# A change to a kernel

A Trainium2 kernel in raw Bass for eight cores. Each change is traced through the code before it is run; then its result is given, and at the end why.

## The inputs

From the reference program:

~~~python
D_MODEL = 2048
BATCH = 4
SEQ = 2048
DEPTH = 1
MLA_HEADS = 8
MLA_NOPE = 128
MLA_ROPE = 64
MLA_QK = MLA_NOPE + MLA_ROPE
MLA_V = 128
Q_LORA = 512
KV_LORA = 256
ROPE_THETA = 10000.0
Q_BLOCK = 128
ML_HEADS = 8
ML_DQK = 128
ML_DV = 128
ML_CONV = 4
ML_CHUNK = 64
F_BIAS_LO = 3.0
F_BIAS_HI = 6.0
MLA_W = MLA_HEADS * MLA_V
ML_W = ML_HEADS * ML_DV
N_GROUPS = 4
EXP_PER_GROUP = 8
N_EXPERTS = N_GROUPS * EXP_PER_GROUP
TOP_K = 2
D_FF_EXPERT = 512
EPS = 1e-6
IN_SIZES = (Q_LORA, KV_LORA, MLA_ROPE, 2 * ML_HEADS * ML_DQK, ML_HEADS * ML_DV, ML_W, ML_HEADS, ML_HEADS, D_MODEL, D_MODEL)
IN_COLS = Q_LORA + KV_LORA + MLA_ROPE + 2 * ML_HEADS * ML_DQK + ML_HEADS * ML_DV + ML_W + 2 * ML_HEADS + 2 * D_MODEL
def setup_inputs(seed: int = 0) -> dict:
    key = jax.random.key(seed)
    ks = jax.random.split(key, 32)
    L = DEPTH
    f32 = jnp.float32
    def nrm(k, shape, fan_in):
        return jax.random.normal(k, shape, f32) * (fan_in ** -0.5)
    def gain(k, shape):
        return 1.0 + 0.02 * jax.random.normal(k, shape, f32)
    def bias(k, shape, s=0.01):
        return s * jax.random.normal(k, shape, f32)
    f_bias = jnp.linspace(F_BIAS_LO, F_BIAS_HI, ML_HEADS, dtype=f32)
    b_mlstm_gates = jnp.stack([bias(ks[13], (L, ML_HEADS), 0.1), f_bias[None, :] + bias(ks[14], (L, ML_HEADS), 0.1)], axis=1)
    positions = jnp.arange(SEQ, dtype=jnp.int32)[None, :] + jax.random.randint(ks[2], (BATCH, 1), 0, 1024, dtype=jnp.int32)
    return {
        "x": jax.random.normal(ks[0], (BATCH, SEQ, D_MODEL), f32),
        "c": jax.random.normal(ks[1], (BATCH, D_MODEL), f32),
        "positions": positions,
        "w_ada": nrm(ks[3], (L, D_MODEL, 6 * D_MODEL), D_MODEL),
        "b_ada": bias(ks[4], (L, 6 * D_MODEL), 0.02),
        "norm_mix_g": gain(ks[5], (L, D_MODEL)),
        "w_in": nrm(ks[6], (L, D_MODEL, IN_COLS), D_MODEL),
        "q_a_norm_g": gain(ks[7], (L, Q_LORA)),
        "w_uq": nrm(ks[8], (L, Q_LORA, MLA_HEADS * MLA_QK), Q_LORA),
        "kv_a_norm_g": gain(ks[9], (L, KV_LORA)),
        "w_ukv": nrm(ks[10], (L, KV_LORA, MLA_HEADS * (MLA_NOPE + MLA_V)), KV_LORA),
        "q_norm_g": gain(ks[11], (L, MLA_QK)),
        "k_norm_g": gain(ks[12], (L, MLA_QK)),
        "conv_w": nrm(ks[15], (L, ML_CONV, 2 * ML_HEADS * ML_DQK), ML_CONV),
        "conv_b": bias(ks[16], (L, 2 * ML_HEADS * ML_DQK)),
        "b_mlstm_gates": b_mlstm_gates,
        "mlstm_norm_g": gain(ks[17], (L, ML_W)),
        "w_proj_a": nrm(ks[18], (L, MLA_W, D_MODEL), MLA_W),
        "w_proj_b": nrm(ks[19], (L, ML_W, D_MODEL), ML_W),
        "w_out": nrm(ks[20], (L, D_MODEL, D_MODEL), D_MODEL),
        "norm_ffn_g": gain(ks[21], (L, D_MODEL)),
        "w_group": nrm(ks[22], (L, D_MODEL, N_GROUPS), D_MODEL),
        "b_group": bias(ks[23], (L, N_GROUPS)),
        "w_router": nrm(ks[24], (L, D_MODEL, N_EXPERTS), D_MODEL),
        "b_router": bias(ks[25], (L, N_EXPERTS)),
        "w_gate_e": nrm(ks[26], (L, N_EXPERTS, D_MODEL, D_FF_EXPERT), D_MODEL),
        "w_up_e": nrm(ks[27], (L, N_EXPERTS, D_MODEL, D_FF_EXPERT), D_MODEL),
        "w_down_e": nrm(ks[28], (L, N_EXPERTS, D_FF_EXPERT, D_MODEL), D_FF_EXPERT),
    }
~~~

## The kernel

This version passes the check below. Parts that the changes do not touch are left out, as marked.

~~~python
import math
import numpy as np
from collections import Counter
from contextlib import ExitStack
import concourse.bass as bass
import concourse.mybir as mybir
from concourse.bass_utils import run_bass_kernel_spmd
from concourse.alu_op_type import AluOpType as ALU
dt = mybir.dt
AF = mybir.ActivationFunctionType
AX = mybir.AxisListType.X
F32 = dt.float32
BF16 = dt.bfloat16
I32 = dt.int32
D = 2048
S = 2048
NB = 4
T = 1024
KC = 16
H = 8
EPS = 1e-6
N_EXP = 32
CAP = 256
N_UNIT = 7
NBLK = 2 * N_EXP + 2 * N_UNIT
NOWHERE = 4095
DFF = 512
C_G, C_CQ, C_CKV, C_KPE, C_KPES, C_I = 0, 4096, 4608, 4864, 4928, 4992
# ... lines 29 to 35 left out
class Room:
    def __init__(self, big, end, top=0):
        self.big, self.end, self.top = big, end, top
    def get(self, n, dtype, parts=128, shape=None):
        at = self.top
        self.top = at + (n * SIZE[dtype] + 63) // 64 * 64
        assert self.top <= self.end, (self.top, self.end)
        v = self.big[0:parts, at // 2:(at + n * SIZE[dtype]) // 2]
        if dtype != BF16:
            v = v.bitcast(dtype)
        if shape is not None:
            names = " ".join("d%d" % i for i in range(len(shape)))
            v = v.rearrange("p (%s) -> p %s" % (names, names), **{"d%d" % i: int(s) for i, s in enumerate(shape)})
        return v
# ... lines 50 to 52 left out
def build(seen):
    nc = bass.Bass("TRN2", target_bir_lowering=False)
    def din(name, shape, d=F32):
# ... lines 56 to 58 left out
    cT_d = din("cT", [128, KC])
# ... lines 60 to 64 left out
    w_ada = din("w_ada", [24, 128, KC * 512])
    b_ada = din("b_ada", [1, 6 * D])
    w_in = din("w_in", [D, NCOL2])
    w_head = din("w_head", [H, 4, 128, KC * 128])
    w_pack = din("w_pack", [H, 128, 1536])
    w_pab = din("w_pab", [1024, 2 * D])
# ... lines 71 to 73 left out
    w_ge = din("w_gate_e", [N_EXP * 512, 2048])
    w_ue = din("w_up_e", [N_EXP * 512, 2048])
    w_de = din("w_down_e", [N_EXP * 512, 2048])
    rec_d = din("rec", [128, 64], I32)
    out_d = nc.dram_tensor("D_out", [T, D], F32, kind="ExternalOutput").ap()
    wb_d = [nc.dram_tensor("D_bf_" + k, [N_EXP * 128, 8192], BF16, kind="Internal").ap() for k in ("gate", "up", "down")]
    xs_d = nc.dram_tensor("D_xs", [T, D], BF16, kind="Internal").ap()
    slot_d = nc.dram_tensor("D_slot", [128 * NBLK, 4], I32, kind="Internal").ap()
    tab_d = nc.dram_tensor("D_tab", [3, H, T], F32, kind="Internal").ap()
    gt_d = nc.dram_tensor("D_gt", [1, 2 * D], F32, kind="Internal").ap()
    def kview(w, c0, c1):
        return w.rearrange("(kc p) n -> p kc n", p=128)[:, :, c0:c1]
    stack = ExitStack()
    with stack:
# ... lines 88 to 96 left out
        def I(name, *point, by=1):
            count[name] += by
            if point:
                assert (name, point) not in stood, (name, point)
                stood[name, point] = count[name]
            return sem(name), by
        def J(name, *point):
            return I(name, *point, by=16)
        def W(name, *point):
            return sem(name), (1 if seen is None else seen[name, point])
# ... lines 107 to 109 left out
        A = Room(big, SBUF_BYTES)
# ... lines 111 to 132 left out
        cond = A.get(KC, BF16)
        small = Room(big, A.top + 512, A.top)
        A.top += 512
        wgate = A.get(KC * 16, BF16, shape=[KC, 16])
        ada_top = A.top
        cT = A.get(KC, F32)
        wada = [A.get(KC * 512, BF16, shape=[KC, 512]) for _ in range(2)]
        rowb = [A.get(512, F32, parts=1) for _ in range(2)]
        badab = [A.get(512, F32, parts=1) for _ in range(2)]
        A.top = ada_top
        gsc_a = A.get(KC, F32)
        gsc_m = A.get(KC, F32)
        moe_top = A.top
        hT = A.get(KC * T, BF16, shape=[KC, T])
        base_top = A.top
        hmT = A.get(H * T, BF16, shape=[H, T])
        oaT = A.get(H * T, BF16, shape=[H, T])
        r1_top = A.top
        state = A.get(H * 256, F32, shape=[H, 256])
        state_b = A.get(H * 256, BF16, shape=[H, 256])
# ... lines 153 to 157 left out
        qhalo = A.get(H * 3, F32, shape=[H, 3])
        khalo = A.get(H * 3, F32, shape=[H, 3])
# ... lines 160 to 209 left out
        def ada_pe(pe):
# ... lines 211 to 215 left out
            for n in range(9):
                if n < 8:
                    b = take(pe)
                    pe.wait_ge(*W("wada%d" % (n % 2), n))
                    for kc in range(KC):
                        i = pe.matmul(bank(b, parts=1), cond[:, kc:kc + 1], wada[n % 2][:, kc, :], start=(kc == 0), stop=(kc == KC - 1))
# ... lines 222 to 235 left out
            if n >= 2:
                v.wait_ge(*W("pe_ada", "col", n - 2))
            v.tensor_tensor(rowb[n % 2], bank(pe_bank["ada", n], parts=1), badab[n % 2], ALU.add).then_inc(*I("v_ada", "row", n))
        def ada_end_dve(v):
            v.wait_ge(*W("pe_ada", "col", 7))
            v.tensor_copy(modT[:, 0:32], bank(MODPS)[:, 0:32]).then_inc(*I("v_ada", "modT"))
            v.wait_ge(*W("v_ada", "modT"))
            v.scalar_tensor_tensor(gsc_a, modT[:, 16:32], 1.0, smallp[:, SP_GMIX:SP_GMIX + 16], ALU.add, ALU.mult).then_inc(*I("v_ada", "end"))
        later_top = SBUF_BYTES - 4096 - 28672
        A.top = later_top
        wada_l = [x.rearrange("p h t -> p (h t)").rearrange("p (k n) -> p k n", n=512) for x in (oaT, hmT)] + [A.get(KC * 512, BF16, shape=[KC, 512])]
        rowb_l = [A.get(512, F32, parts=1) for _ in range(3)]
        badab_l = [A.get(512, F32, parts=1) for _ in range(3)]
        cosC = A.get(T, BF16, parts=64)
        sinC = A.get(T, BF16, parts=64)
        def later_pool(g, n):
            m = n % 3
            if n >= 11:
                later_gate_pool(g, n - 3)
            if n == 10:
                g.wait_ge(*W("pe_ada", "col", 7))
            g.dma_start(out=wada_l[m].rearrange("p (a k) n -> p a (k n)", a=4), in_=w_ada[n].rearrange("p (a n) -> p a n", a=4)).then_inc(*J("wadl%d" % m, n))
            g.dma_start(out=badab_l[m], in_=b_ada[0:1, n * 512:(n + 1) * 512]).then_inc(*J("badl%d" % m, n))
        def later_gate_pool(g, n):
            g.wait_ge(*W("v_adl", "row", n))
            if 8 <= n < 12 or 20 <= n < 24:
                gg = n - 8 if n < 12 else n - 16
                g.dma_start(out=gt_d[0:1, gg * 512:(gg + 1) * 512], in_=rowb_l[n % 3]).then_inc(*J("gt%d" % (n % 3), n))
        def later_end_pool(g):
            for n in (21, 22, 23):
                later_gate_pool(g, n)
        GATES = ("gt0", 21), ("gt1", 22), ("gt2", 23)
        def later_pe(pe, n):
            later_mm_pe(pe, n)
            later_col_pe(pe, n - 1)
        def later_dve(v, n):
            later_col_dve(v, n - 1)
            later_row_dve(v, n)
        def later_mm_pe(pe, n):
            b = take(pe)
            pe.wait_ge(*W("wadl%d" % (n % 3), n))
            for kc in range(KC):
                i = pe.matmul(bank(b, parts=1), cond[:, kc:kc + 1], wada_l[n % 3][:, kc, :], start=(kc == 0), stop=(kc == KC - 1))
            i.then_inc(*I("pe_adl", "mm", n))
            emptied[b] = ("v_adl", "row", n)
            pe_bank["adl", n] = b
        def later_col_pe(pe, n):
            if 12 <= n < 20:
                b = take(pe)
                pe.wait_ge(*W("v_adl", "row", n))
                for j in range(4):
                    i = pe.matmul(bank(b)[:, j:j + 1], rowb_l[n % 3][0:1, j * 128:(j + 1) * 128], ones_f[0:1, 0:1])
                i.then_inc(*I("pe_adl", "col", n))
                emptied[b] = ("v_adl", "col", n)
                pe_bank["adl", "col", n] = b
        def later_row_dve(v, n):
            v.wait_ge(*W("pe_adl", "mm", n))
            v.wait_ge(*W("badl%d" % (n % 3), n))
            if 12 <= n - 3 < 20:
                v.wait_ge(*W("pe_adl", "col", n - 3))
            elif n >= 11:
                v.wait_ge(*W("gt%d" % (n % 3), n - 3))
            v.tensor_tensor(rowb_l[n % 3], bank(pe_bank["adl", n], parts=1), badab_l[n % 3], ALU.add).then_inc(*I("v_adl", "row", n))
        def later_col_dve(v, n):
            if 12 <= n < 20:
                v.wait_ge(*W("pe_adl", "col", n))
                v.tensor_copy(modT[:, 4 * n:4 * n + 4], bank(pe_bank["adl", "col", n])[:, 0:4]).then_inc(*I("v_adl", "col", n))
# ... lines 303 to 309 stand in the diff
                src = (w_ge, w_ue, w_de)[k][e * 512:(e + 1) * 512, :]
                dst = wb_d[k][e * 128:(e + 1) * 128, :].rearrange("p (a n) -> (p a) n", a=4)
                g.dma_start(out=dst, in_=src).then_inc(*J("conv", i))
        def zeros_pool(g):
            g.memset(state, 0.0).then_inc(*I("g_init"))
            g.memset(state_b, 0.0).then_inc(*I("g_init"))
            g.memset(carry, 0.0).then_inc(*I("g_init", "zeros"))
            g.memset(tabs, NOWHERE).then_inc(*I("g_init", "nowhere"))
            g.wait_ge(*W("g_init", "nowhere"))
            g.dma_start(out=slot_d.rearrange("(p b) c -> p (b c)", p=128), in_=tabs.rearrange("p b c -> p (b c)")).then_inc(*J("nowhere", "all"))
        A.top = work_top
        posi = A.get(2 * T, I32, parts=64)
        ang = A.get(2 * T, F32, parts=64)
        ry = A.get(2 * T, F32, parts=64)
        rkf = A.get(2 * T, F32, parts=64)
        rki = A.get(2 * T, I32, parts=64)
        rwr = A.get(2 * T, F32, parts=64)
        rsf = A.get(2 * T, F32, parts=64)
        def rope_sp(sp):
            sp.dma_start(out=posi, in_=pos_d.to_broadcast([64, 2 * T])).then_inc(*J("posi", "all"))
        def rope_dve(v, part):
            if part == 0:
                v.wait_ge(*W("posi", "all"))
                v.tensor_copy(ang, posi).then_inc(*I("v_rope", "ang0"))
                v.wait_ge(*W("v_rope", "ang0"))
                v.tensor_scalar(ang, ang, invf[0:64, :], None, ALU.mult).then_inc(*I("v_rope", "ang"))
            for name, shift in ((("sin", 0.0),) if part == 0 else (("cos", math.pi / 2),)):
                if part:
                    v.wait_ge(*W("a_rope", "sin"))
                v.wait_ge(*W("v_rope", "ang"))
                v.tensor_scalar(ry, ang, shift, None, ALU.add).then_inc(*I("v_rope", name, 0))
                v.wait_ge(*W("v_rope", name, 0))
                v.tensor_scalar(rkf, ry, 1.0 / (2 * math.pi), None, ALU.mult).then_inc(*I("v_rope", name, 1))
                v.wait_ge(*W("v_rope", name, 1))
                v.tensor_copy(rki, rkf).then_inc(*I("v_rope", name, 2))
                v.wait_ge(*W("v_rope", name, 2))
                v.tensor_copy(rkf, rki).then_inc(*I("v_rope", name, 3))
                for k, c in enumerate((6.28125, 1.9350051879882812e-3, 3.0199160695e-7)):
                    v.wait_ge(*W("v_rope", name, 3 + k))
                    v.scalar_tensor_tensor(ry, rkf, -c, ry, ALU.mult, ALU.add).then_inc(*I("v_rope", name, 4 + k))
                v.wait_ge(*W("v_rope", name, 6))
                v.tensor_scalar(rwr, ry, math.pi, -2 * math.pi, ALU.is_gt, ALU.mult).then_inc(*I("v_rope", name, 7))
                v.wait_ge(*W("v_rope", name, 7))
                v.tensor_tensor(ry, ry, rwr, ALU.add).then_inc(*I("v_rope", name, 8))
                v.wait_ge(*W("v_rope", name, 8))
                v.tensor_scalar(rwr, ry, -math.pi, 2 * math.pi, ALU.is_lt, ALU.mult).then_inc(*I("v_rope", name, 9))
                v.wait_ge(*W("v_rope", name, 9))
                v.tensor_tensor(ry, ry, rwr, ALU.add).then_inc(*I("v_rope", name, 10))
                v.wait_ge(*W("v_rope", name, 10))
                v.tensor_scalar(ry, ry, 3.1415925, -3.1415925, ALU.min, ALU.max).then_inc(*I("v_rope", name, 11))
            if part == 1:
                v.tensor_scalar(sinC, rsf[:, 0:T], sgn[0:64, :], None, ALU.mult).then_inc(*I("v_rope"))
                v.tensor_scalar(sinO, rsf[:, T:2 * T], sgn[0:64, :], None, ALU.mult).then_inc(*I("v_rope", "end"))
        def rope_act(a):
            a.wait_ge(*W("v_rope", "sin", 11))
            a.activation(rsf, ry, AF.Sin).then_inc(*I("a_rope", "sin"))
            a.wait_ge(*W("v_rope", "cos", 11))
            a.activation(cosC, ry[:, 0:T], AF.Sin).then_inc(*I("a_rope"))
            a.activation(cosO, ry[:, T:2 * T], AF.Sin).then_inc(*I("a_rope", "end"))
        A.top = work_top
        nx = [A.get(D, F32) for _ in range(3)]
        nxs = [A.get(D, BF16) for _ in range(2)]
        norm_end = A.top
        nssq = [small.get(1, F32) for _ in range(2)]
        nrstd = [small.get(1, F32) for _ in range(2)]
        def norm_sp(sp, tag, src):
            for tb in range(8):
                if tb >= 3:
                    sp.wait_ge(*W("a_" + tag, "xs", tb - 3))
                sp.dma_start(out=nx[tb % 3], in_=src[tb * 128:(tb + 1) * 128, :]).then_inc(*J("nx%d" % (tb % 3), tag, tb))
# ... lines 380 to 393 left out
        def norm_pe(pe, tag, pieces):
            for tb in range(8):
                pe.wait_ge(*W("a_" + tag, "xs", tb))
                for half in range(2):
# ... lines 398 to 402 left out
                    emptied[b] = ("v_" + tag, "hT", tb, half)
# ... lines 404 to 406 left out
        def norm_dve(v, tag, pieces):
# ... lines 408 to 411 left out
            for tb in range(8):
                if tb + 1 < 8:
                    rstd(tb + 1)
                for half in range(2):
                    v.wait_ge(*W("pe_" + tag, "tr", tb, half))
                    pb = bank(pe_bank[tag, tb, half], BF16)
                    for j in range(8):
                        kc = half * 8 + j
                        i = v.tensor_scalar(hT[:, kc, tb * 128:(tb + 1) * 128], pb[:, j * 128:(j + 1) * 128],
                                            gsc_a[:, kc:kc + 1], sh_a[:, kc:kc + 1], ALU.mult, ALU.add)
                        i.then_inc(*I("v_" + tag, *(("hT", tb, half) if j == 7 else ())))
                if tb in pieces:
                    later_dve(v, pieces[tb])
        def fm(pe, b, w, m, rhs, t0, n, nk=KC, m0=0):
            for kc in range(nk):
                i = pe.matmul(bank(b)[0:m, 0:n], w[:, kc, m0:m0 + m], rhs[:, kc, t0:t0 + n], start=(kc == 0), stop=(kc == nk - 1))
            return i
# ... lines 429 to 446 left out
        def gate_pool(g, tag, t):
            g.dma_start(out=wgate, in_=kview(w_in, C_I, C_I + 16)).then_inc(*J("wg", tag))
        def gate_mm_pe(pe, tag, t):
            pe.wait_ge(*W("wg", tag))
            for tg in range(2):
                for k, m0 in (("i", 0), ("f", 8)):
                    b = take(pe)
                    fm(pe, b, wgate, 8, hT, tg * 512, 512, m0=m0).then_inc(*I("pe_" + tag, k, tg))
# ... lines 455 to 546 left out
        def kv_places():
            k = {"w": A.get(KC * 256, BF16, shape=[KC, 256]), "wpe": A.get(KC * 128, BF16, shape=[KC, 128])}
# ... lines 549 to 555 left out
        def kv_pool(g, tag, k):
            g.dma_start(out=k["w"], in_=kview(w_in, C_CKV, C_CKV + 256)).then_inc(*J("wkv", tag))
            g.dma_start(out=k["wpe"], in_=kview(w_in, C_KPE, C_KPE + 128)).then_inc(*J("wpe", tag))
        def kv_pe(pe, tag, k):
            pe.wait_ge(*W("wkv", tag))
            for tg in range(2):
                for c in range(2):
                    b = take(pe)
                    fm(pe, b, k["w"], 128, hT, tg * 512, 512, m0=c * 128).then_inc(*I("pe_" + tag, "ck", tg, c))
# ... lines 565 to 568 left out
                for n, m0 in ((1, 0), (2, 64)):
                    b = take(pe)
                    fm(pe, b, k["wpe"], 64, hT, tg * 512, 512, m0=m0).then_inc(*I("pe_" + tag, "p", tg, n))
# ... lines 572 to 639 left out
        def ctx_head_pe(pe, hh):
# ... lines 641 to 643 left out
            for tg in range(2):
                b = take(pe)
                fm(pe, b, wk, 128, hT, tg * 512, 512).then_inc(*I(P, "k", hh, tg))
# ... lines 647 to 649 left out
            fm(pe, b, wq, 128, hT, T - 3, 3).then_inc(*I(P, "pq", hh))
            emptied[b] = (VS, "qhalo", hh)
            pe_bank["mc", "pq", hh] = b
            for tg in range(2):
                b = take(pe)
                fm(pe, b, wv, 128, hT, tg * 512, 512).then_inc(*I(P, "v", hh, tg))
# ... lines 656 to 731 left out
        A.top = work_top
# ... lines 733 to 735 left out
        A.top = ctx_top
        ws_c = [A.get(3 * KC * 128, BF16, shape=[3, KC * 128]) for _ in range(2)]
        ctx_head_top = A.top
        A.top = max(ctx_head_top, norm_end)
        kv_c = kv_places()
        ws_c[0] = A.get(3 * KC * 128, BF16, shape=[3, KC * 128])
        assert A.top <= later_top
        A.top = ctx_head_top
        hp_c = ctx_head_places()
        assert A.top <= later_top
        A.top = work_top
# ... lines 747 to 750 left out
        A.top = max(A.top, norm_end)
        kv_o = kv_places()
        wcq = A.get(KC * 512, BF16, shape=[KC, 512])
# ... lines 754 to 756 left out
        gap_top = A.top
        ws_o = [A.get(KC * 128, BF16, shape=[KC, 128]) for _ in range(4)]
        pack = [A.get(1536, BF16)]
        ws_end = A.top
        A.top = own_top
# ... lines 762 to 779 left out
        assert A.top <= gap_top, (A.top, gap_top)
        A.top = ws_end
        rd = A.get(512, F32)
        qt2 = A.get(512, F32, parts=64)
        assert A.top <= SBUF_BYTES
# ... lines 785 to 795 left out
        def ctx_pool(g):
# ... lines 797 to 807 left out
            for hh in range(H):
                if hh + 1 < H:
# ... lines 810 to 814 left out
        def ctx_pe(pe):
            after(pe, ("consts_b", "all"))
            norm_pe(pe, "nc", CTX_PIECES)
            after(pe, ("v_nc", "hT", 7, 1))
# ... lines 819 to 821 left out
            for hh in range(H):
                ctx_head_pe(pe, hh)
                later_pe(pe, 13 + hh)
        def ctx_act(a):
# ... lines 826 to 831 left out
            for hh in range(H):
                ctx_head_act(a, hh)
        def ctx_dve(v):
            after(v, ("v_ada", "end"), ("v_rope", "end"))
            norm_dve(v, "nc", CTX_PIECES)
            after(v, ("a_nc", "xs", 7), ("pe_nc", "tr", 7, 1), ("v_nc", "hT", 7, 1))
# ... lines 838 to 842 left out
            for hh in range(H):
# ... lines 844 to 851 left out
        def own_pool(g):
# ... lines 853 to 856 left out
            g.dma_start(out=wcq, in_=kview(w_in, C_CQ, C_CQ + 512)).then_inc(*J("wcq", "all"))
# ... lines 858 to 862 left out
            experts_bf16_pool(g, 0, 5)
        def own_pe(pe):
            norm_pe(pe, "no", OWN_PIECES)
            after(pe, ("v_no", "hT", 7, 1))
# ... lines 867 to 870 left out
            for tg in range(2):
                for c in range(4):
                    b = take(pe)
                    fm(pe, b, wcq, 128, hT, tg * 512, 512, m0=c * 128).then_inc(*I("pe_cq", "cq", tg, c))
# ... lines 875 to 897 left out
                    a.copy(cq[:, c, :], pb).then_inc(*I("a_cq"))
                    a.activation(cqsq[:, c, :], pb, AF.Square).then_inc(*I("a_cq", "cq", tg, c))
                a.wait_ge(*W("pe_cq", "ss", tg))
                a.activation(cqr, bank(pe_bank["cq", "ss", tg]), AF.Ln, bias=C_EPS, scale=1.0 / 512).then_inc(*I("a_cq", "ln", tg))
                a.wait_ge(*W("a_cq", "ln", tg))
                a.activation(cqr, cqr, AF.Exp, scale=-0.5).then_inc(*I("a_cq", "r", tg))
        def own_dve(v):
            after(v, ("pe_mc", "u", 7, 7), ("v_mc", "st", 7, 7), ("a_mc", "sb", 7))
            norm_dve(v, "no", OWN_PIECES)
            after(v, ("a_no", "xs", 7), ("pe_no", "tr", 7, 1), ("v_no", "hT", 7, 1), ("v_gc", "gates"), ("pe_adl", "mm", 23))
            gate_dve(v, "go", tab_o, True)
            kv_dve(v, "ko", kv_o, T)
            gate_tr_dve(v, "go", tab_o, True)
            for tg in range(2):
                v.wait_ge(*W("a_cq", "r", tg))
                for c in range(4):
                    v.scalar_tensor_tensor(cqnT[:, c, tg * 512:(tg + 1) * 512], cq[:, c, :], smallp[:, SP_GQA + c:SP_GQA + c + 1],
                                           cqr, ALU.mult, ALU.mult).then_inc(*I("v_cq", "cqn", tg, c))
        TURNS = "tmtmtmtmttmttm" + "tttm" * 9 + "ttttt"
        def in_turns(mlstm, attention):
            for hh in range(H):
                for who in TURNS:
                    next(mlstm if who == "m" else attention)
        m_banks, t_banks = [0, 1, 2, 3], [4, 5, 6, 7]
        def bank_of(pe, banks, keep=False):
            b = next(x for x in banks if x not in held)
            banks.remove(b)
            banks.append(b)
            if keep:
                held.add(b)
            if b in emptied:
                pe.wait_ge(*W(*emptied[b]))
            return b
        def give_back(banks, b, user):
            held.discard(b)
            banks.remove(b)
            banks.append(b)
            emptied[b] = user
        OWN_DONE = (("a_go", "emt"), ("v_go", "gates"), ("pe_go", "uT"), ("v_ko", "pss", 1), ("pe_ko", "pss", 1), ("v_cq", "cqn", 1, 3),
                    ("pe_cq", "ss", 1), ("tab", "emt"))
        def head_w_pool(g, hh, i):
            if hh:
                g.wait_ge(*W("pe_mo", "kvqo"[i], hh - 1, 1))
            g.dma_start(out=ws_o[i].rearrange("p k n -> p (k n)"), in_=w_head[hh, i]).then_inc(*J("who%d" % i, hh))
        def head_pack_pool(g, hh):
            if hh >= 2:
                g.wait_ge(*W("pe_at", "v", hh - 2, 3))
            g.dma_start(out=pack[hh % 2], in_=w_pack[hh]).then_inc(*J("pack%d" % (hh % 2), hh))
        def heads_sp(sp):
            after(sp, *OWN_DONE)
            for hh in range(H):
                for k, n, last in (("a", 1, ("v_mo", "Qa")), ("U", 0, ("v_mo", "Wx")), ("emt", 2, ("v_mo", "dm"))):
                    if hh:
                        sp.wait_ge(*W(*last, hh - 1, 1))
                    sp.dma_start(out=hp_o[k], in_=tab_d[n, hh:hh + 1, :].to_broadcast([128, T])).then_inc(*J("bc_" + k, hh))
        def heads_pool(g):
            after(g, *OWN_DONE)
            head_pack_pool(g, 1)
            n = 0
            for hh in range(H):
                if hh:
                    g.wait_ge(*W("v_mo", "convk", hh - 1))
                    g.wait_ge(*W("v_mo", "convq", hh - 1))
                g.tensor_copy(hp_o["kpre"][:, 0:3], khalo[:, hh, :]).then_inc(*I("g_mo"))
                g.tensor_copy(hp_o["qpre"][:, 0:3], qhalo[:, hh, :]).then_inc(*I("g_mo", "halo", hh))
                if hh + 1 < H:
                    for i in range(4):
# ... lines 965 to 971 stand in the diff
                        if jd >= 0:
                            x = pT[n % 4][:, jd * 128:jd * 128 + 128]
                            g.wait_ge(*W("a_at", "p", hh, tg, i))
                            g.tensor_tensor(x, x, maskA, ALU.mult).then_inc(*I("g_at", "p", hh, tg, i))
                        n += 1
        def mlstm_pe(pe):
            P, AS, VS, p = "pe_mo", "a_mo", "v_mo", hp_o
            for hh in range(H):
                for i, k in enumerate("kvqo"):
                    pe.wait_ge(*W("who%d" % i, hh))
                    for tg in range(2):
                        b = bank_of(pe, m_banks)
                        fm(pe, b, ws_o[i], 128, hT, tg * 512, 512).then_inc(*I(P, k, hh, tg))
                        emptied[b] = (AS, k, hh, tg)
                        pe_bank["mo", k, hh, tg] = b
                    yield
                for k, src, ready, user in (("trk", "KT", (VS, "KT"), (VS, "Kg")), ("trv", "VT", (AS, "v1"), (AS, "V"))):
                    b = bank_of(pe, m_banks)
                    pe.wait_ge(*W(*ready, hh))
                    for c in range(8):
                        i = pe.transpose(bank(b, BF16)[:, c * 128:(c + 1) * 128], p[src][:, c * 128:(c + 1) * 128], ident_b)
                    i.then_inc(*I(P, k, hh))
                    emptied[b] = user + (hh,)
                    pe_bank["mo", k, hh] = b
                yield
                hb = db = None
                for c in range(8):
                    cs = slice(c * 128, (c + 1) * 128)
                    js = slice(c % 4 * 128, (c % 4 + 1) * 128)
                    tg = c // 4
                    if c % 4 == 0:
                        hb, db = bank_of(pe, m_banks, True), bank_of(pe, m_banks, True)
                        pe_bank["mo", "hb", hh, tg], pe_bank["mo", "db", hh, tg] = hb, db
                    b = bank_of(pe, m_banks)
                    if c == 0:
                        pe.wait_ge(*W(VS, "QT", hh))
                    pe.matmul(bank(b)[:, 0:128], p["KT"][:, cs], p["QT"][:, cs]).then_inc(*I(P, "s", hh, c))
                    emptied[b] = (VS, "sm", hh, c)
                    pe_bank["mo", "s", hh, c] = b
                    b = bank_of(pe, m_banks)
                    if c == 0:
                        pe.wait_ge(*W(VS, "Kg", hh))
                        pe.wait_ge(*W(AS, "V", hh))
                    pe.matmul(bank(b)[:, 0:128], p["Kg"][:, c, :], p["V"][:, c, :])
                    pe.matmul(bank(b)[:, 128:256], p["Kg"][:, c, :], ones_b).then_inc(*I(P, "u", hh, c))
                    emptied[b] = (VS, "st", hh, c)
                    pe_bank["mo", "u", hh, c] = b
                    yield
                    pe.wait_ge(*W(VS, "sm", hh, c))
                    if c:
                        pe.wait_ge(*W(AS, "sb", hh, c - 1))
                    else:
                        pe.wait_ge(*W(VS, "Qa", hh, 1))
                    sm = p["Sm"][c % 2]
                    pe.matmul(bank(hb)[:, js], p["V"][:, c, :], sm, start=True, stop=False)
                    pe.matmul(bank(hb)[:, js], state_b[:, hh, 0:128], p["QaT"][:, cs], start=False, stop=True)
                    pe.matmul(bank(db)[:, js], ones_b, sm, start=True, stop=False)
                    pe.matmul(bank(db)[:, js], state_b[:, hh, 128:256], p["QaT"][:, cs], start=False, stop=True).then_inc(*I(P, "hd", hh, c))
                    if c % 4 == 3:
                        give_back(m_banks, hb, (VS, "num", hh, tg))
                        give_back(m_banks, db, (AS, "abs", hh, tg))
                    if c in (5, 7):
                        if c == 7:
                            yield
                        tg = 0 if c == 5 else 1
                        b = bank_of(pe, m_banks)
                        pe.wait_ge(*W(AS, "sq", hh, tg))
# ... lines 1039 to 1042 left out
        def sigmoid_act(a, AS, dst, tmp, src, name):
            a.activation(tmp, src, AF.Exp, scale=-1.0).then_inc(*I(AS, *name, 0))
# ... lines 1045 to 1048 left out
        def mlstm_act(a):
            P, AS, VS, p, t = "pe_mo", "a_mo", "v_mo", hp_o, tab_o
            for hh in range(H):
# ... lines 1052 to 1130 left out
        def mlstm_dve(v):
            P, AS, VS, p, t = "pe_mo", "a_mo", "v_mo", hp_o, tab_o
            for hh in range(H):
# ... lines 1134 to 1217 left out
        def attention_pe(pe):
            n = 0
            for hh in range(H):
                w1, w2, w3 = wuq[hh % 2], wuqs[hh % 2], wukv[hh % 2]
                def queries(tg):
                    sl = slice(tg * 512, (tg + 1) * 512)
                    b = bank_of(pe, t_banks)
                    fm(pe, b, w1, 128, cqnT, tg * 512, 512, nk=4).then_inc(*I("pe_at", "qn", hh, tg))
# ... lines 1226 to 1228 left out
                    fm(pe, b, w1, 64, cqnT, tg * 512, 512, nk=4, m0=128).then_inc(*I("pe_at", "qr", hh, tg))
# ... lines 1230 to 1244 left out
                def keys(kg):
                    b = bank_of(pe, t_banks)
                    fm(pe, b, w3, 128, ckvnT, kg * 512, 512, nk=2).then_inc(*I("pe_at", "k", hh, kg))
# ... lines 1248 to 1320 left out
        order = [(hh, tg, i) for hh in range(H) for tg in range(2) for i in range(len(KBS[tg]))]
        def attention_act(a):
            n = 0
            for hh in range(H):
# ... lines 1325 to 1373 left out
                    for i in range(len(KBS[tg]) + 2):
                        if i < len(KBS[tg]):
                            kb = KBS[tg][i]
                            cs = slice(max(0, kb - 8 - 4 * tg) * 128, 512)
                            a.wait_ge(*W("pe_at", "s", hh, tg, i))
                            if n >= 4:
                                h4, t4, i4 = order[n - 4]
                                a.wait_ge(*W("pe_at", "o", h4, t4, i4))
                            a.activation(pT[n % 4][:, cs], bank(pe_bank["s", hh, tg, i])[:, cs], AF.Exp, scale=rk[:, kb:kb + 1]).then_inc(*I("a_at", "p", hh, tg, i))
                            n += 1
                        if i == len(KBS[tg]) + 1:
                            nb, db = pe_bank["nd", hh, tg]
                            a.wait_ge(*W("pe_at", "o", hh, tg, len(KBS[tg]) - 1))
                            if hh or tg:
                                a.wait_ge(*W("v_at", "oa", *((hh, 0) if tg else (hh - 1, 1))))
                            a.activation(rd, bank(db), AF.Ln).then_inc(*I("a_at", "lnd", hh, tg))
                            a.wait_ge(*W("a_at", "lnd", hh, tg))
                            a.activation(rd, rd, AF.Exp, scale=-1.0).then_inc(*I("a_at", "rd", hh, tg))
                        yield
        def attention_dve(v):
            for hh in range(H):
                def queries(tg):
                    sl = slice(tg * 512, (tg + 1) * 512)
                    if hh or tg:
                        v.wait_ge(*W("v_at", "q", *((hh, 0) if tg else (hh - 1, 1))))
                    v.wait_ge(*W("a_at", "sqr", hh, tg))
                    v.scalar_tensor_tensor(qt1, bank(pe_bank["qr", hh, tg])[0:64, :], smallp[0:64, SP_GQR:SP_GQR + 1], cosO[:, sl], ALU.mult, ALU.mult).then_inc(*I("v_at", "t1", hh, tg))
                    v.wait_ge(*W("pe_at", "qs", hh, tg))
                    v.scalar_tensor_tensor(qt2, bank(pe_bank["qs", hh, tg])[0:64, :], smallp[0:64, SP_GQRS:SP_GQRS + 1], sinO[:, sl], ALU.mult, ALU.mult).then_inc(*I("v_at", "t2", hh, tg))
                    v.wait_ge(*W("v_at", "t2", hh, tg))
                    v.tensor_tensor(qt1, qt1, qt2, ALU.add).then_inc(*I("v_at", "t", hh, tg))
                def query_norms(tg):
                    sl = slice(tg * 512, (tg + 1) * 512)
                    v.wait_ge(*W("a_at", "r", hh, tg))
                    if hh:
                        v.wait_ge(*W("pe_at", "s", hh - 1, 1, 15))
                    v.scalar_tensor_tensor(qnT[:, sl], bank(pe_bank["qn", hh, tg]), smallp[:, SP_GQN:SP_GQN + 1], qr_, ALU.mult, ALU.mult).then_inc(*I("v_at", "qn", hh, tg))
                    v.wait_ge(*W("v_at", "t", hh, tg))
                    v.tensor_tensor(qrT[:, sl], qt1, qr_[0:64, :], ALU.mult).then_inc(*I("v_at", "q", hh, tg))
                for tg in range(2):
                    queries(tg)
                    yield
                    query_norms(tg)
                    yield
                for kg in range(4):
                    if kg == 3:
                        v.wait_ge(*W("pe_at", "kss", hh, 3))
                        if hh:
                            v.wait_ge(*W("a_at", "p", hh - 1, 1, 15))
                        v.tensor_tensor(rk, bank(pe_bank["kss", hh])[:, 0:16], kss_pe, ALU.add).then_inc(*I("v_at", "kss", hh))
                    yield
                for tg in range(2):
                    for i in range(len(KBS[tg]) + 2):
                        if i == len(KBS[tg]) + 1:
                            nb, db = pe_bank["nd", hh, tg]
                            v.wait_ge(*W("a_at", "rd", hh, tg))
                            v.tensor_tensor(oaT[:, hh, tg * 512:(tg + 1) * 512], bank(nb), rd, ALU.mult).then_inc(*I("v_at", "oa", hh, tg))
                        yield
        def heads_pe(pe):
            after(pe, *OWN_DONE)
            in_turns(mlstm_pe(pe), attention_pe(pe))
        def heads_act(a):
            after(a, *OWN_DONE)
            in_turns(mlstm_act(a), attention_act(a))
        def heads_dve(v):
            after(v, *OWN_DONE)
            in_turns(mlstm_dve(v), attention_dve(v))
# ... lines 1441 to 1446 stand in the diff
        wgb = [A.get(KC * 256, BF16, shape=[KC, 256]) for _ in range(2)]
        wpb = [A.get(8 * 256, BF16, shape=[8, 256]) for _ in range(2)]
        wout_top = A.top
        wout = [A.get(KC * 512, BF16, shape=[KC, 512]) for _ in range(3)]
# ... lines 1451 to 1484 stand in the diff
            after(a, ("v_at", "oa", 7, 1), ("pe_at", "o", 7, 1, 15), ("v_mo", "hm", 7, 1))
            for c in range(KC):
                for tg in range(2):
                    for n, k in enumerate("ab"):
                        a.wait_ge(*W("pe_pr", "g" + k, c, tg))
                        if c:
                            a.wait_ge(*W("v_pr", "m" + k, c - 1, tg))
                        a.activation(psg[tg][n], bank(pe_bank["pr", "g" + k, c, tg]), AF.Sigmoid).then_inc(*I("a_pr", "g" + k, c, tg))
        def proj_dve(v):
            later_end_dve(v)
            after(v, ("v_at", "oa", 7, 1), ("pe_at", "o", 7, 1, 15), ("a_at", "rd", 7, 1), ("v_mo", "hm", 7, 1))
            for c in range(KC):
                for tg in range(2):
                    if c:
                        v.wait_ge(*W("v_pr", "mix", c - 1, tg))
                    for n, k in enumerate("ab"):
                        v.wait_ge(*W("pe_pr", k, c, tg))
                        v.wait_ge(*W("a_pr", "g" + k, c, tg))
                        v.tensor_tensor(pm[tg][n], bank(pe_bank["pr", k, c, tg]), psg[tg][n], ALU.mult).then_inc(*I("v_pr", "m" + k, c, tg))
                    v.wait_ge(*W("v_pr", "mb", c, tg))
                    v.tensor_tensor(mixT[:, c, tg * 512:(tg + 1) * 512], pm[tg][0], pm[tg][1], ALU.add).then_inc(*I("v_pr", "mix", c, tg))
        A.top = pw_top
        wrt = A.get(KC * 36, BF16, shape=[KC, 36])
        brt = A.get(36, F32)
        junk2 = A.get(D, BF16)
        ssq2 = A.get(1, F32)
        rstd2 = A.get(1, F32)
        lg = A.get(8 * 36, F32, shape=[8, 36])
        route_top = A.top
        A2 = Room(big, r1_top, base_top)
        gt_a_bc = A2.get(D, F32)
        xb = [A2.get(D, F32) for _ in range(2)]
        xs2 = [A2.get(D, BF16) for _ in range(2)]
        def wout_pool(g):
            after(g, ("pe_pr", "b", 15, 1), ("v_pr", "mix", 15, 1), ("a_pr", "gb", 15, 1))
            wout_w_pool(g, 3)
            g.dma_start(out=wrt, in_=w_rt.rearrange("(kc p) n -> p kc n", p=128)).then_inc(*J("wrt", "all"))
        def wout_sp(sp):
            after(sp, ("pe_pr", "b", 15, 1), ("v_pr", "mix", 15, 1), ("a_pr", "gb", 15, 1))
            after(sp, *GATES)
            sp.dma_start(out=gt_a_bc, in_=gt_d[0:1, 0:D].to_broadcast([128, D])).then_inc(*J("gta", "all"))
            sp.dma_start(out=brt, in_=b_rt.to_broadcast([128, 36])).then_inc(*J("brt", "all"))
            for tb in range(9):
                if tb < 8:
                    if tb >= 2:
                        sp.wait_ge(*W("a_wo", "xs", tb - 2))
                        sp.wait_ge(*W("xmid%d" % (tb % 2), tb - 2))
                    sp.dma_start(out=xb[tb % 2], in_=x_own[tb * 128:(tb + 1) * 128, :]).then_inc(*J("xb%d" % (tb % 2), tb))
                if tb > 0:
                    m = tb - 1
                    sp.wait_ge(*W("v_wo", "x", m, 3))
                    sp.dma_start(out=out_d[m * 128:(m + 1) * 128, :], in_=xb[m % 2]).then_inc(*J("xmid%d" % (m % 2), m))
                    sp.wait_ge(*W("a_wo", "xs", m))
                    sp.dma_start(out=xs_d[m * 128:(m + 1) * 128, :], in_=xs2[m % 2]).then_inc(*J("xsd%d" % (m % 2), m))
        def wout_pe(pe):
            after(pe, ("v_pr", "mix", 15, 1))
            def stage_a(tb):
                for n in range(4):
                    if tb == 0:
                        pe.wait_ge(*W("wout%d" % n, "all"))
                    b = take(pe)
                    for kc in range(KC):
                        i = pe.matmul(bank(b), mixT[:, kc, tb * 128:(tb + 1) * 128], wout[n][:, kc, :], start=(kc == 0), stop=(kc == KC - 1))
                    i.then_inc(*I("pe_wo", "o", tb, n))
                    emptied[b] = ("v_wo", "x", tb, n)
                    pe_bank["wo", tb, n] = b
            stage_a(0)
            for tb in range(8):
# ... lines 1553 to 1555 left out
                for half in range(2):
# ... lines 1557 to 1561 left out
                    emptied[b] = ("v_wo", "hT", tb, half)
# ... lines 1563 to 1566 left out
                pe.wait_ge(*W("v_wo", "hT", tb, 1))
                for kc in range(KC):
                    i = pe.matmul(bank(b)[:, 0:36], hT[:, kc, tb * 128:(tb + 1) * 128], wrt[:, kc, :], start=(kc == 0), stop=(kc == KC - 1))
# ... lines 1570 to 1572 left out
        def wout_act(a):
            after(a, ("pe_pr", "b", 15, 1), ("v_pr", "mix", 15, 1))
# ... lines 1575 to 1586 left out
        def wout_dve(v):
            after(v, ("pe_pr", "b", 15, 1), ("v_pr", "mix", 15, 1), ("gta", "all"), ("brt", "all"))
# ... lines 1589 to 1600 left out
            for tb in range(8):
# ... lines 1602 to 1605 left out
                for half in range(2):
                    v.wait_ge(*W("pe_wo", "tr", tb, half))
                    pb = bank(pe_bank["wo", "tr", tb, half], BF16)
                    for j in range(8):
                        kc = half * 8 + j
                        i = v.tensor_scalar(hT[:, kc, tb * 128:(tb + 1) * 128], pb[:, j * 128:(j + 1) * 128],
                                            gsc_m[:, kc:kc + 1], sh_m[:, kc:kc + 1], ALU.mult, ALU.add)
                        i.then_inc(*I(vs, *(("hT", tb, half) if j == 7 else ())))
                v.wait_ge(*W("pe_wo", "lg", tb))
                v.tensor_tensor(lg[:, tb, :], bank(pe_bank["wo", "lg", tb])[:, 0:36], brt, ALU.add).then_inc(*I(vs, "lg", tb))
        A.top = route_top
# ... lines 1617 to 1622 left out
        assert A.top <= wout_top
# ... lines 1624 to 1639 left out
        def route_dve(v):
# ... lines 1641 to 1652 left out
                v.tensor_reduce(top, key, AX, ALU.max).then_inc(*I(vs, name, "top"))
# ... lines 1654 to 1713 left out
            v.tensor_scalar(r["ublk"], r["ublk"], 2.0, float(2 * N_EXP - 2), ALU.mult, ALU.add).then_inc(*I(vs, "ublk"))
# ... lines 1715 to 1761 left out
        for e in range(N_EXP):
# ... lines 1763 to 1766 left out
        A.top = moe_top
        gt_m_bc = A.get(D, F32)
        xg = [[A.get(D, BF16) for _ in range(2)] for _ in range(2)]
        xgT = [A.get(KC * CAP, BF16, shape=[KC, CAP]) for _ in range(2)]
        sg = [A.get(4 * CAP, BF16, shape=[4, CAP]) for _ in range(2)]
        yb = [[A.get(D, F32) for _ in range(2)]]
        assert A.top <= r1_top
        NR = 7
        A.top = r1_top
        ring = [A.get(8192, BF16) for _ in range(3)]
        assert A.top <= pw_top
        A.top = wout_top
        ring += [A.get(8192, BF16) for _ in range(3)]
        yb.append([A.get(D, F32)])
        assert A.top <= SBUF_BYTES
        A.top = pw_top
        yb[1].append(A.get(D, F32))
        ring.append(A.get(8192, BF16))
        assert A.top <= wout_top
        KIND = "gud"
        def place(s, blk):
            k, n = steps[s]
            return 2 * n + blk if k == "e" else 2 * N_EXP + 2 * n + blk
        def weights_pool(g, i):
# ... lines 1791 to 1798 left out
            if k == "e" and 3 * at + n in EARLY:
# ... lines 1800 to 1827 left out
        def moe_begin_pool(g):
            for k, n in (("w", N_EXP * 512 - 1), ("x", T - 1)):
                bound[k] = g.alloc_register("bound_" + k)
                g.reg_mov(bound[k], n)
            after(g, ("pe_wo", "o", 7, 3), ("conv", EARLY[-1]))
# ... lines 1833 to 1866 left out
        def moe_pe(pe):
            tokens_pe(pe, 0)
            for s in range(NS):
                for n, k in enumerate("gu"):
# ... lines 1871 to 1875 left out
                    for j in range(2):
                        b = take(pe)
                        for h in range(2):
                            for kc in range(KC):
                                fc = 2 * j + h
                                i = pe.matmul(bank(b)[:, h * CAP:(h + 1) * CAP], w[:, kc, fc * 128:(fc + 1) * 128], xgT[s % 2][:, kc, :], start=(kc == 0), stop=(kc == KC - 1))
# ... lines 1882 to 2061 left out
def kernel(**inp):
# ... lines 2063 to 2089 left out
    wi = np.asarray(inp["w_in"], f32)[0]
# ... lines 2091 to 2095 left out
    assert w_in2.shape == (D, NCOL2)
    wpa = np.asarray(inp["w_proj_a"], f32)[0]
    wpb_ = np.asarray(inp["w_proj_b"], f32)[0]
    w_pab = np.ascontiguousarray(np.concatenate(
# ... lines 2100 to 2109 left out
    shared = {
# ... lines 2111 to 2113 left out
        "D_w_pab": w_pab, "D_w_out": np.asarray(inp["w_out"], f32)[0],
# ... lines 2115 to 2136 left out
~~~

## The check

Each version is built for the chip and then run in the instruction-level simulator with its race detector on. The run must end, and the outputs must be finite and agree with the reference within bounds. A version can fail by a data race, a semaphore race, a deadlock, NaN or inf, wrong values, a read of memory that it has not written, or a refusal by the build. The simulator fills memory that was never written with NaN and refuses most reads of bytes that still belong to an earlier tile. The race detector takes semaphore waits and drains, with what follows from them, as order. Queue order serves between TensorE's matmuls and transposes, except in the row-tile case below; on another engine it does not order a compute instruction's write after an earlier compute instruction's read, whatever the distance. It also counts as data races, when nothing orders them, two engines on one PSUM bank and 32-partition quadrant, reads included; two matmuls from different row tiles of one tiling mode into one bank and quadrant; and two Pool instructions in which different Q7 cores both read or both write the same 16 partitions, the cores being counted from each operand's start partition. A wait on an engine's compute instruction covers its earlier compute instructions. Most reads of SBUF or PSUM bytes last written under another tensor's name are refused, padding included.

## Change 1, to the kernel above

~~~diff
--- before.py
+++ after.py
@@ -303,7 +303,7 @@
         def later_end_dve(v):
             v.wait_ge(*W("v_adl", "col", 19))
             v.scalar_tensor_tensor(gsc_m, modT[:, 64:80], 1.0, smallp[:, SP_GFFN:SP_GFFN + 16], ALU.add, ALU.mult).then_inc(*I("v_adl", "end"))
-        EARLY = [i for i in range(3 * N_EXP) if i % 2]
+        EARLY = [i for i in range(3 * N_EXP) if i % 2][:46]
         def experts_bf16_pool(g, first, n):
             for i in EARLY[first:first + n]:
                 e, k = divmod(i, 3)
@@ -965,7 +965,9 @@
                         head_w_pool(g, hh + 1, i)
                 if hh and hh + 1 < H:
                     head_pack_pool(g, hh + 1)
-                experts_bf16_pool(g, 5 + 5 * hh, 5 if hh + 1 < H else 4)
+                if hh + 1 == H:
+                    proj_first_pool(g)
+                experts_bf16_pool(g, 5 + 5 * hh, 5 if hh + 1 < H else 2)
                 for tg in range(2):
                     for i, kb in enumerate(KBS[tg]):
                         jd = kb - 8 - 4 * tg
@@ -1441,6 +1443,11 @@
         A.top = r1_top
         mixT = A.get(KC * T, BF16, shape=[KC, T])
         mix_top = A.top
+        first_top = gap_top
+        A.top = first_top
+        wfirst = A.get(KC * 256, BF16, shape=[KC, 256]), A.get(8 * 256, BF16, shape=[8, 256])
+        assert A.top <= first_top + 4 * KC * 256
+        A.top = mix_top
         psg = [[A.get(512, F32) for _ in range(2)] for _ in range(2)]
         pm = [[A.get(512, F32) for _ in range(2)] for _ in range(2)]
         pw_top = A.top
@@ -1451,34 +1458,39 @@
         A.top = mix_top
         wout.append(A.get(KC * 512, BF16, shape=[KC, 512]))
         assert A.top <= pw_top
+        wgb_of = [wfirst[0] if c == 0 else wgb[c % 2] for c in range(KC)]
+        wpb_of = [wfirst[1] if c == 0 else wpb[c % 2] for c in range(KC)]
         def proj_w_pool(g, c):
-            if c >= 2:
+            if c >= 3:
                 g.wait_ge(*W("pe_pr", "b", c - 2, 1))
-            g.dma_start(out=wgb[c % 2], in_=kview(w_in, C_G + c * 256, C_G + (c + 1) * 256)).then_inc(*J("wgb%d" % (c % 2), c))
-            g.dma_start(out=wpb[c % 2], in_=kview(w_pab, c * 256, (c + 1) * 256)).then_inc(*J("wpb%d" % (c % 2), c))
+            g.dma_start(out=wgb_of[c], in_=kview(w_in, C_G + c * 256, C_G + (c + 1) * 256)).then_inc(*J("wgb%d" % (c % 2 if c else 2), c))
+            g.dma_start(out=wpb_of[c], in_=kview(w_pab, c * 256, (c + 1) * 256)).then_inc(*J("wpb%d" % (c % 2 if c else 2), c))
+        def proj_first_pool(g):
+            g.wait_ge(*W("pe_mo", "o", H - 1, 1))
+            proj_w_pool(g, 0)
         def wout_w_pool(g, n):
             g.dma_start(out=wout[n], in_=kview(w_out, n * 512, (n + 1) * 512)).then_inc(*J("wout%d" % n, "all"))
         def proj_pool(g):
             after(g, ("v_at", "oa", 7, 1), ("pe_at", "o", 7, 1, 15), ("a_at", "rd", 7, 1), ("v_mo", "hm", 7, 1), ("a_mo", "r", 7, 1))
-            for c in range(KC):
+            for c in range(1, KC):
                 proj_w_pool(g, c)
                 if c in (2, 4, 6):
                     wout_w_pool(g, c // 2 - 1)
                 if c >= 8 and c % 2 == 0:
-                    experts_bf16_pool(g, 44 + (c - 8) // 2, 1)
+                    experts_bf16_pool(g, 42 + (c - 8) // 2, 1)
         def proj_pe(pe):
             after(pe, ("v_at", "oa", 7, 1), ("v_mo", "hm", 7, 1))
             for c in range(KC):
-                pe.wait_ge(*W("wgb%d" % (c % 2), c))
-                pe.wait_ge(*W("wpb%d" % (c % 2), c))
+                pe.wait_ge(*W("wgb%d" % (c % 2 if c else 2), c))
+                pe.wait_ge(*W("wpb%d" % (c % 2 if c else 2), c))
                 for tg in range(2):
                     for k, m0, src in (("a", 0, oaT), ("b", 128, hmT)):
                         b = take(pe)
-                        fm(pe, b, wgb[c % 2], 128, hT, tg * 512, 512, m0=m0).then_inc(*I("pe_pr", "g" + k, c, tg))
+                        fm(pe, b, wgb_of[c], 128, hT, tg * 512, 512, m0=m0).then_inc(*I("pe_pr", "g" + k, c, tg))
                         emptied[b] = ("a_pr", "g" + k, c, tg)
                         pe_bank["pr", "g" + k, c, tg] = b
                         b = take(pe)
-                        fm(pe, b, wpb[c % 2], 128, src, tg * 512, 512, nk=8, m0=m0).then_inc(*I("pe_pr", k, c, tg))
+                        fm(pe, b, wpb_of[c], 128, src, tg * 512, 512, nk=8, m0=m0).then_inc(*I("pe_pr", k, c, tg))
                         emptied[b] = ("v_pr", "m" + k, c, tg)
                         pe_bank["pr", k, c, tg] = b
         def proj_act(a):
~~~

### Trace

1. The diff, hunk by hunk.
 - `EARLY` is cut to its first 46 entries (semaphore `conv`, DRAM `wb_d`).
 - `heads_pool` at hh=7 first calls `proj_first_pool`, then converts 2 experts' pieces instead of 4.
 - New tiles `wfirst` at `gap_top`: 8192 + 4096 bytes per partition.
 - `wgb_of` and `wpb_of` send c=0 to `wfirst`. c=0 uses semaphores `wgb2` and `wpb2`. The reuse wait starts at c=3. `proj_pool` starts at c=1, and its conversions start at index 42.
 - `proj_pe` reads the new views and waits on the new names.

2. Do the conversions still cover `EARLY`? The odd i below 96 number 48; the slice ends at i=91. `own_pool` does 0..4. Heads hh=0..6 do 5..39, and hh=7 starts at 40 with 2, giving 40 and 41. `proj_pool` at c=8,10,12,14 does 42..45. Each of the 46 is issued once, so no `stood` assertion fires. `("conv", EARLY[-1])` names i=91, the last issued, and its count is the full total 46·16. Pieces 93 and 95 are no longer converted. The printed test `3 * at + n in EARLY` now sends them where the even pieces go; the body of that branch is left out.

3. Which bytes does `wfirst` take? `ws_o` is four tiles of 16·128·2 = 4096 bytes from `gap_top`. `wfirst[0]` lies over `ws_o[0]` and `ws_o[1]`, `wfirst[1]` over `ws_o[2]`, ending 12288 past `gap_top`. The assertion allows 16384. The tiles placed from `own_top` end at or below `gap_top` by `assert A.top <= gap_top`, while `pack[0]`, `rd` and `qt2` follow `ws_o`. The concurrent head 7 tiles that are printed are not touched.

4. Is the early load ordered after the old readers of `ws_o`? `mlstm_pe` issues k, v, q, o, each with tg 0 and 1, so `("pe_mo", "o", 7, 1)` is the last matmul on `ws_o` in the kernel. Matmuls complete in program order as the Trainium skill's TensorE page states, and the wait covers the earlier ones. The head 7 weight DMAs had landed before that: PE waits on `who%d` before each group. Later-ada tiles possibly beneath were already replaced by `ws_o` weights, and the new write follows those through the same PE wait.

5. Can that wait deadlock? Pool stalls before the head 7 masks `("g_at","p",7,...)`. In `TURNS`, the four m steps for k, v, q, o come after at most four t steps, which are the two `queries`/`query_norms` pairs. Keys fill the next four t turns; scores, which need masks, come later. The string has 8+27+5 = 40 t turns, and attention has 8+14+18 = 40 steps, so no masked step of head 6 slips into head 7 or the reverse. Head 6's masks were issued in Pool's previous trip. Weights and pack for head 7 were issued at hh=6, and the halo copies for head 7 stand before the new call. The bodies of `mlstm_act` and `mlstm_dve` are left out, but the same turns order them. No cycle appears.

6. Are the semaphores consistent? `wgb2` and `wpb2` take one increment of 16 each, with point 0. `wgb1` gets c=1,3,5..., `wgb0` gets c=2,4.... PE waits `c % 2 if c else 2`, which matches the DMA side. c=3 waits `("pe_pr","b",1,1)` and c=4 waits `("pe_pr","b",2,1)`, so each increment follows the PE wait on the former load under that name.

7. Does dropping the wait at c=2 expose `wgb[0]`? Its first writer is now c=2, since c=0 lives in `wfirst`; c=1 is the first on `wgb[1]`. Both follow the unchanged `after` list, just as the former c=0 and c=1 loads did. There is no earlier projection reader to protect.

8. The lost wait at c=2 also stood before `wout_w_pool(g, 0)`. Do head tiles lie under `wout[0]`? The `after` list names the last DVE results `oa` and `hm`, the last ACT results `rd` and `r`, and the last attention matmul. Pool's masks feed that matmul; the broadcasts and halo copies feed DVE work before `hm`. So heads are finished by the list itself, and `pe_pr b 0` is not needed for them.

9. Could `wout[0]` or the projection tiles hit `wfirst` while PE still reads c=0? From `r1_top`: mixT 32768, psg and pm 16384, wgb and wpb 24576, so `wout_top` is at +73728 and `wout[0]` ends at +90112. For `gap_top`, the printed lower bound is state 8192, state_b 4096, halos 256, norm 32768, kv weights 12288, wcq 16384: +73984. This is above `wout_top`, so mixT, psg, pm, wgb and wpb cannot meet `wfirst`.

10. That bound leaves `wout[0]` open by 16128 bytes, and the rest of the total cannot be formed. Lines 153 to 157, 549 to 555 and 754 to 756 are left out, so what they add is not claimed. The printed code does need long-lived `ckvnT` (2×2048 bf16, 8192 bytes), rotary tables and key-rope data, and `cq` and `cqsq` with four 512-wide pieces beside `wcq`. No printed line places `wout[0]` on `wfirst`. The question stays as the main risk.

11. `wout[1]` and `wout[2]` come at c=4 and c=6, after `("pe_pr","b",2,1)` and `("pe_pr","b",4,1)`. PE's c=0 reads precede these, so overlap there is harmless. `wout[3]` and the MoE ring come later still.

12. Are the operands legal and written before their first read? Both loads stay on the Pool queue, where the DMA page allows a dtype cast. The views have the old shapes [16,256] and [8,256], and `fm` slices m0=0 and 128 of 256 columns. Every byte of `wfirst` is written by the two DMAs, and PE waits for the full 16 of each. `hT` is not rewritten until `wout_dve`. PSUM use and `emptied` are unchanged.

13. Weighing. No fault is established. The riskiest new access is the `wfirst` load during head 7, closed by `g.wait_ge(*W("pe_mo", "o", H - 1, 1))`. Next is `wout[0]`, now issued without a wait on c=0; a race there would need `gap_top` below +90112, which the visible needs make unlikely. The forecast is a pass.

Verdict before the run: it passes the check (chance of passing: 85 in 100).

### Result

The version passed the check. It also gave the right result on a Trainium2 chip.

## Why change 1 passed

A near version failed with a semaphore race:

~~~text
SemaphoreRace: Pool (I-25897) increments semaphore 156:wgb0 from 16 to 32 and is not ordered after PE (I-6933)'s wait for it >= 16, which can be met by Pool (I-25870) (incremented it to 16) and also by this update: on hardware the wait may pass after either.
~~~

From that version to this one:

~~~diff
--- before.py
+++ after.py
@@ -1464,6 +1464,6 @@
             if c >= 3:
                 g.wait_ge(*W("pe_pr", "b", c - 2, 1))
-            g.dma_start(out=wgb_of[c], in_=kview(w_in, C_G + c * 256, C_G + (c + 1) * 256)).then_inc(*J("wgb%d" % (c % 2), c))
-            g.dma_start(out=wpb_of[c], in_=kview(w_pab, c * 256, (c + 1) * 256)).then_inc(*J("wpb%d" % (c % 2), c))
+            g.dma_start(out=wgb_of[c], in_=kview(w_in, C_G + c * 256, C_G + (c + 1) * 256)).then_inc(*J("wgb%d" % (c % 2 if c else 2), c))
+            g.dma_start(out=wpb_of[c], in_=kview(w_pab, c * 256, (c + 1) * 256)).then_inc(*J("wpb%d" % (c % 2 if c else 2), c))
         def proj_first_pool(g):
             g.wait_ge(*W("pe_mo", "o", H - 1, 1))
@@ -1482,6 +1482,6 @@
             after(pe, ("v_at", "oa", 7, 1), ("v_mo", "hm", 7, 1))
             for c in range(KC):
-                pe.wait_ge(*W("wgb%d" % (c % 2), c))
-                pe.wait_ge(*W("wpb%d" % (c % 2), c))
+                pe.wait_ge(*W("wgb%d" % (c % 2 if c else 2), c))
+                pe.wait_ge(*W("wpb%d" % (c % 2 if c else 2), c))
                 for tg in range(2):
                     for k, m0, src in (("a", 0, oaT), ("b", 128, hmT)):
~~~

The place most easily broken is the semaphore for chunk 0's weights. `wfirst` lets the c=0 load run during head 7, and the c=2 load no longer waits for PE's matmuls on chunk 0, because the guard is now `if c >= 3:`. With `"wgb%d" % (c % 2)` both loads would increment `wgb0`: c=0 brings it to 16, c=2 to 32, with no wait on `("pe_pr", "b", 0, 1)` between them.

The near version did that, and its message reports it: Pool's rise of `wgb0` from 16 to 32 is not ordered after PE's wait for 16, which either increment can meet. The Trainium skill's DMA page gives the hardware reason: two DMAs in flight on one semaphore can fill each other's count, so a wait can pass before the first load has landed.

The line that keeps it right is `"wgb%d" % (c % 2 if c else 2)`, with its `wpb` twin and the same expression in `proj_pe`. Chunk 0 alone uses `wgb2`. On `wgb0` the first load is then c=2, and c=4 waits for `("pe_pr", "b", 2, 1)`, which follows PE's wait for c=2.

The bytes are guarded separately: `g.wait_ge(*W("pe_mo", "o", H - 1, 1))` holds the write of `wfirst` until the last matmul on `ws_o`.

The trace in hindsight. The forecast was right. Step 6 decided it by matching names and increments; step 4 closed the byte reuse. Step 7 asked of the dropped wait only what it meant for the bytes of `wgb[0]`, not for the count on `wgb0`; step 6 had covered that.

Step 9 claims too much where it says "the printed lower bound is": its sizes are right, `nx` and `nxs` included at 3·8192 + 2·4096 = 32768, but these start at `work_top`, and the lines that set `work_top` are left out, so +73984 is no bound that the printed lines alone prove.

Step 10 rests on left-out lines, and it calls `wout[0]` the main risk where step 13 ranks it second. The pass settles for the simulator that `wout[0]` does not race with `wfirst`; step 2's unseen branch and step 5's left-out bodies also gave no fault.

To carry over. When a prefetch gets its own buffer and the reuse wait of a later load is dropped, check that the two loads no longer share a completion semaphore, or that the later load's increment is still ordered after the wait or after the first load's increment: separate bytes do not order the increment that a wait may meet.
